# A change to a kernel

A Trainium2 kernel in raw Bass. Each change is traced through the code before it is run; then its result is given, and at the end why.

## The inputs

From the reference program:

~~~python
D_MODEL = 1024
BATCH = 1
SEQ = 512
DEPTH = 2
HEAD_DIM = 64
N_HEADS_MIX = D_MODEL // HEAD_DIM
H_MOBA = N_HEADS_MIX // 4
H_NSA = N_HEADS_MIX // 2
H_SB = N_HEADS_MIX - H_MOBA - H_NSA
D_MIX = N_HEADS_MIX * HEAD_DIM
ROT_DIM = HEAD_DIM // 4
ROPE_THETA = 500000.0
Q_BLOCK = 128
MOBA_BLOCK = 256
MOBA_TOPK = 3
NSA_KV_HEADS = 2
NSA_GROUP = H_NSA // NSA_KV_HEADS
NSA_CMP_LEN = 32
NSA_CMP_STRIDE = 16
NSA_CMP_HIDDEN = 256
NSA_SLC_BLOCK = 64
NSA_SLC_TOPN = 16
NSA_WINDOW = 512
NSA_FORCE_SCORE = 1e4
MEM_TOKENS = 256
X_HEADS = 4
X_HEAD_DIM = D_MODEL // X_HEADS
D_FF = 2816
CONV_WIDTH = 3
MAX_POS_OFFSET = 4096
EPS = 1e-6
NEG = -1e30
PROJ_SIZES = (H_MOBA * HEAD_DIM,) * 3 + (H_NSA * HEAD_DIM,) + (NSA_KV_HEADS * HEAD_DIM,) * 6 + (3 * H_NSA,) + (H_SB * HEAD_DIM,) * 3
D_PROJ = sum(PROJ_SIZES)
kernel_name = 'hybrid_moba_nsa_stickbreaking_block'
~~~

The reference program's inputs, by name, type and shape:

~~~text
x: float32 [1, 512, 1024]
mem: float32 [1, 256, 1024]
positions: int32 [1, 512]
norm_mix_pre: float32 [2, 1024]
norm_mix_post: float32 [2, 1024]
w_in: float32 [2, 1024, 2840]
w_out: float32 [2, 1024, 1024]
cmp_pe_k: float32 [2, 32, 64]
cmp_pe_v: float32 [2, 32, 64]
cmp_wk1: float32 [2, 2048, 256]
cmp_wk2: float32 [2, 256, 64]
cmp_wv1: float32 [2, 2048, 256]
cmp_wv2: float32 [2, 256, 64]
norm_x_pre: float32 [2, 1024]
norm_x_post: float32 [2, 1024]
norm_mem: float32 [2, 1024]
x_wq: float32 [2, 1024, 1024]
x_wk: float32 [2, 1024, 1024]
x_wv: float32 [2, 1024, 1024]
x_wo: float32 [2, 1024, 1024]
norm_ffn_pre: float32 [2, 1024]
norm_ffn_post: float32 [2, 1024]
ffn_w_up: float32 [2, 1024, 5632]
ffn_conv_w: float32 [2, 3, 2816]
ffn_conv_b: float32 [2, 2816]
ffn_w_down: float32 [2, 2816, 1024]
~~~

## The kernel

This version passes the check below. Parts that the changes do not touch are left out, as marked.

~~~python
import numpy as np
import concourse.bass as bass
from concourse import mybir
from contextlib import ExitStack
F32 = mybir.dt.float32
F32R = mybir.dt.float32r
I32 = mybir.dt.int32
ACT = mybir.ActivationFunctionType
ALU = mybir.AluOpType
AX = mybir.AxisListType
P = 128
D = 1024
S = 512
T = S // P
# ... lines 15 to 18 left out
FF = 2816
NF = FF // P
# ... lines 21 to 24 left out
CMPP = 32
# ... lines 26 to 32 left out
U_SEVEN, SEVENS = 40, 18
# ... lines 34 to 36 left out
GROUPS = [(0, "moba"), (1, "moba"), (6, "sb"), (2, "sel"), (2, "cmp"), (2, "win"), (3, "sel"), (3, "cmp"), (3, "win"),
# ... lines 38 to 111 left out
    half, k = divmod(p, KD)
    return ((1, 2, 3), (2, 3, 6))[half][k % 3] if inst else (2, 4)[half] + p % 4
def pieces_ahead(inst):
    return 3 if inst else 4
# ... lines 116 to 122 stand in the diff
        return 7 * w + 7 if w < SEVENS - 1 else 7 * w + 6
    i = PARTS.index(part)
    return i if w == 0 else 7 * w - 1 + (i + 1 if i else 0)
def part_at(place):
    for w in range(SEVENS):
# ... lines 128 to 132 left out
def plain_before(n):
    if n > 2 * UNITS:
        return 2 * (UNITS - SEVENS) + plain_before(n - 2 * UNITS)
    return n if n <= 2 * U_SEVEN else max(2 * U_SEVEN, n - 2 * SEVENS)
# ... lines 137 to 139 left out
    def __init__(self, sem, per_layer, start=0):
        self.sem, self.per_layer, self.start, self.seen = sem, per_layer, start, 0
    def at(self, l, n):
        return l * self.per_layer + (n + self.start)
def build(nc, x, mem, positions, norm_mix_pre, norm_mix_post, w_in, w_out, cmp_pe_k, cmp_pe_v,
# ... lines 145 to 148 left out
    with ctx:
        place = [(nc.sbuf_base + 63) // 64 * 64]
        def region(nbytes):
            at = place[0]
            place[0] += (nbytes + 31) // 32 * 32
            assert place[0] <= nc.sbuf_usable_end, place
            return at
        def view(name, shape, dt, offset):
            return nc.alloc_sbuf_tensor_at(name, shape, dt, offset=offset)
        def new(name, shape, dt=F32):
            return view(name, shape, dt, region(int(np.prod(shape[1:])) * 4))
        raw = new("raw", [P, RING, UW])
        w_hi = new("w_hi", [P, RING, UW], F32R)
        WL = region(RING * UW * 4)
# ... lines 163 to 165 left out
        X = region(2 * KD * S * 4 + CMPP * 4)
        a_hi = view("a_hi", [P, KD, S], F32R, X)
        a_lo = view("a_lo", [P, KD, S], F32R, X + KD * S * 4)
        qT = view("qT", [P, 8, S], F32, X)
        kT = view("kT", [P, 4, S], F32, X + KD * S * 4)
        nsa_kT = view("nsa_kT", [P, CMPP + 2 * S], F32, X + (KD + 4) * S * 4)
        cprobT = view("cprobT", [P, 2, 2, P], F32, X + (KD + 6) * S * 4 + CMPP * 4)
        vc_tiles = view("vc_tiles", [P, T, 2, HD], F32, X + (KD + 7) * S * 4 + CMPP * 4)
        Y = region(T * NPROJ * 4)
# ... lines 175 to 178 left out
        xq_hi = view("xq_hi", [P, KD, S], F32R, Y + 16384)
        xk_hi = view("xk_hi", [P, KD, MEM], F32R, Y + 32768)
        gain_row = view("gain_row", [P, D], F32, Y + 40960)
        gT = view("gT", [P, NF, S], F32, Y)
        up_hi = [view(f"up_hi{i}", [P, UW], F32R, Y + at) for i, at in enumerate((16384, 8192))]
        up_lo = [view(f"up_lo{i}", [P, UW], F32R, Y + at) for i, at in enumerate((24576, 32768))]
        R = region(T * D * 4)
        rows = view("rows", [P, T, D], F32, R)
        oT = view("oT", [P, KD, S], F32, R)
        xq_lo = view("xq_lo", [P, KD, S], F32R, R)
# ... lines 189 to 195 left out
        V = region(1024)
        vec_rows = view("vec_rows", [P, 2, P], F32, V)
        keep_16 = view("keep_16", [P, 256], F32, V)
        vec_a, vec_b = vec_rows[:, 0, :], vec_rows[:, 1, :]
# ... lines 200 to 206 stand in the diff
        xkT = view("xkT", [P, KD, MEM], F32, W + 16384)
        xk_lo = view("xk_lo", [P, KD, MEM], F32R, W + 16384)
        m_hi = view("m_hi", [P, KD, MEM], F32R, W + 24576)
        xb, xb_hi, xb_lo = ([view(f"{name}{i}", [P, 16 * 62], dt, W + 3968 * (3 * i + j)) for i in range(2)]
                            for j, (name, dt) in enumerate((("xb", F32), ("xb_hi", F32R), ("xb_lo", F32R))))
        mem_rows = view("mem_rows", [P, 2, D], F32, W + 24576)
        squares = view("squares", [P, D], F32, W)
# ... lines 214 to 228 stand in the diff
        keep_15 = new("keep_15", [P, 256])
        ident = new("ident", [P, P])
        causal = new("causal", [P, S + 8])
        cmp_mask = new("cmp_mask", [P, T, CMPP])
        cmp_valid = new("cmp_valid", [P, T])
        vecs = new("vecs", [P, 152])
# ... lines 235 to 252 left out
        banks = ctx.enter_context(nc.psum_tensor("banks", [P, 8 * 512], F32))
        def bank(b, n=512, at=0, rows_=P):
            return banks[0:rows_, b * 512 + at:b * 512 + at + n]
        signals = {}
        def signal(name, per_layer, start=0):
            s = Signal(ctx.enter_context(nc.semaphore(name)), per_layer, start)
            signals[name] = s
            return s
        def plain(name):
            return ctx.enter_context(nc.semaphore(name))
# ... lines 263 to 269 left out
        hi_made = signal("hi_made", 2 * (UNITS - SEVENS))
        lo_made = signal("lo_made", 2 * (UNITS - SEVENS), 2 * RING)
# ... lines 272 to 364 left out
        part_spent = signal("part_spent", 3 + 6 * SEVENS)
        part_summed = signal("part_summed", 4 * SEVENS)
        piece_hi = signal("piece_hi", 6 * SEVENS)
        piece_lo = signal("piece_lo", 6 * SEVENS)
        part_22_hi = signal("part_22_hi", SEVENS)
# ... lines 370 to 376 stand in the diff
        gT_done = signal("gT_done", NF)
        g_hi = signal("g_hi", 12)
        g_lo = signal("g_lo", 12)
        made = {}
        def inc(ins, s, n=1):
            made[id(s)] = made.get(id(s), 0) + n
            return ins.then_inc(s.sem, n)
# ... lines 384 to 438 left out
        def wait_spent(eng, l, w, part):
            if part == "22":
                wait_unit(eng, l, U_SEVEN + w)
            else:
                eng.wait_ge(part_spent.sem, part_spent.at(l, 3 + nth(PARTS, w, part)))
        def wait_place(eng, l, w, part):
# ... lines 445 to 447 left out
            elif old < -1:
                eng.wait_ge(part_spent.sem, part_spent.at(l, old + 5))
            elif old == -1:
                wait_unit(eng, l, U_SEVEN - 1)
            else:
                wait_spent(eng, l, *part_at(old))
        def column(w, b):
# ... lines 455 to 465 stand in the diff
            return v[:, 4 * i:4 * i + 4, 256 * j:256 * j + 256]
        def place_free(u):
            return u - 1 if 2 <= u < 4 or U_UP + 2 <= u < U_UP + 4 else u + 1
# ... lines 469 to 510 left out
        def wait_cols(eng, l, done, n, u, m):
            if m == 0:
                eng.wait_ge(done.sem, done.at(l, n + 1))
# ... lines 514 to 526 left out
        def s_bank(i, hp, n, at=0):
            return bank(2 * (scored(i) % 2) + hp, n, at)
        def keys(row, n, extra=0):
            if row < 4:
                return kT[:, row, 0:n]
            at = CMPP + S * (row - 4)
# ... lines 533 to 574 left out
        def block_dst(j):
            kind, row = BLOCKS[j]
            return (qT[:, row, :], HD ** -0.5) if kind == "q" else (keys(row, S), 1.0)
        def down_parts(k, n=1):
            if k < 4:
                return first_hi[:, k:k + n, :], first_lo[:, k:k + n, :]
# ... lines 581 to 583 left out
        def _(sp):
# ... lines 585 to 592 left out
            sp.dma_start(pos_i[0:NCMP, 4:5],
                         positions[:, 16:S].rearrange("b (j c) -> (b j) c", c=16)[:, 15:16], allow_slow_non_contiguous=True).then_inc(pro_pos, 16)
            sp.dma_start(h[:, 2:4], x_tiles[:, 2:4]).then_inc(pro_x2, 16)
            for l in range(DEPTH):
# ... lines 597 to 599 left out
                for u in range(0 if l else 2, UNITS):
                    if U_SEVEN + 2 <= u < U_SEVEN + SEVENS + 2:
# ... lines 602 to 625 left out
        def _(pool):
            def link(ins, n):
                ins.then_inc(pro_pool, 1)
                pool.wait_ge(pro_pool, n)
# ... lines 630 to 643 left out
            pool.tensor_copy(causal[:, S - P:S], stage[:, 1, :]).then_inc(pro_pool, 1)
# ... lines 645 to 648 left out
            pool.memset(causal[:, 0:S - P], 0.0).then_inc(pro_pool, 1)
            pool.memset(causal[:, S:S + 8], NEG).then_inc(pro_pool, 1)
            pool.memset(den[:], 0.0).then_inc(pro_const, 1)
            for l in range(DEPTH):
# ... lines 653 to 701 left out
                def part_low(w, part):
                    u = U_SEVEN + w
                    pool.wait_ge(piece_hi.sem, piece_hi.at(l, nth(HI_PARTS, w, part)))
                    hi, lo = part_of(w_hi, w, part), part_of(w_lo, w, part)
                    if part in ("11", "12"):
                        src = quarter(u, part == "12", 0)
                    elif part == "s4":
                        src = s4_sum[:]
                    else:
                        src = part_of(w_sum, w, part)
# ... lines 712 to 766 left out
        def _(act):
            count = [0]
            def link(ins):
                count[0] += 1
                ins.then_inc(act_chain, 1)
                act.wait_ge(act_chain, count[0])
# ... lines 773 to 787 left out
            for l in range(DEPTH):
                def cast_halves(n):
                    plain_units = UNITS - SEVENS
                    while next_half[0] < min(2 * plain_units * l + plain_before(n), 2 * plain_units * DEPTH):
# ... lines 792 to 794 left out
                        if (half if at_l == 0 and u == 0 else not half):
                            act.wait_ge(raw_landed[u % RING], landed(at_l, u))
                            if u == U_DOWN:
                                wait_spent(act, at_l, SEVENS - 1, "s1")
# ... lines 799 to 808 left out
                if l == 0:
                    act.wait_ge(pro_raw, 16)
                    act.activation(hi_half(0, 0)[:, 0], raw_half(0, 0)[:, 0], ACT.Copy).then_inc(pro_cast, 1)
# ... lines 812 to 879 left out
                def block_copy(j):
                    act.wait_ge(blk_psum.sem, blk_psum.at(l, 8 + j + 1))
                    dst, scale = block_dst(j)
# ... lines 883 to 914 left out
                def copy_o(m, done, n):
                    act.wait_ge(done.sem, done.at(l, n))
                    inc(act.activation(oT[:, m, :], bank(6), ACT.Copy), oT_done)
                def exponentials(i):
                    if KIND[i] == "sb":
# ... lines 920 to 922 left out
                        link(act.activation(both(i), both(i), ACT.Exp, scale=-1.0))
                        inc(act.activation(both(i), both(i), ACT.Ln, bias=1.0), sb_l)
                    else:
                        for hp in range(2):
# ... lines 927 to 929 left out
                            inc(act.activation(probs(i, hp), s_bank(i, hp, item_keys(i), key_at(i)), ACT.Exp, scale=-1.0,
# ... lines 931 to 934 left out
                def copy_T(i):
# ... lines 936 to 938 left out
                    if KIND[i] == "cmp":
                        if m >= 4:
                            act.wait_ge(pv.sem, pv.at(l, LAST[GROUPS.index((m - 2, "cmp"))] + 1))
                        inc(act.activation(cprobT[:, m % 2], bank(4, 2 * P).rearrange("p (h q) -> p h q", h=2), ACT.Copy), copied_act)
                    elif KIND[i] == "sb":
                        wait_pT(act, l, i)
                        inc(act.activation(pT(i), bank(4, 1024).rearrange("p (h x) -> p h x", h=2)[:, :, 0:n], ACT.Exp), copied_act)
                    else:
                        wait_pT(act, l, i)
                        inc(act.activation(pT(i)[:, 0], bank(4, n), ACT.Copy), copied_act)
                def xk_copy(n):
                    wait_cols(act, l, xk_psum, n // 2, U_XK + n // 2, n % 2)
                    inc(act.activation(xkT[:, n, :], bank(7, MEM, MEM * (n % 2)), ACT.Copy), xk_ready)
                def o_parts(j):
                    act.wait_ge(oT_done.sem, oT_done.at(l, max(OT_ORDER.index(2 * j), OT_ORDER.index(2 * j + 1)) + 1))
                    inc(act.activation(a_hi[:, 2 * j:2 * j + 2, :], oT[:, 2 * j:2 * j + 2, :], ACT.Copy), o_hi)
                for i in range(STEPS + 1):
# ... lines 956 to 971 left out
                    if i == 0:
                        inc(act.activation(gates[:], proj[:, :, NG:NG + 24], ACT.Exp, scale=-1.0), gated)
# ... lines 974 to 984 left out
                inc(act.activation(xk_hi[:], xkT[:], ACT.Copy), xk_hi_made)
# ... lines 986 to 990 left out
                for b in range(4):
                    wait_xv(act, l, b)
                    inc(act.activation(xv_hi[:, b // 2, 512 * (b % 2):512 * (b % 2) + 512], bank(b), ACT.Copy), xv_hi_made)
# ... lines 994 to 996 left out
                def xq_part(m):
                    wait_cols(act, l, xq_psum, m // 2, U_XQ + m // 2, m % 2)
                    inc(act.activation(xq_hi[:, m, :], bank(m % 4), ACT.Copy, scale=256 ** -0.5), xq_hi_made)
# ... lines 1000 to 1013 left out
                def copy_xT(i):
# ... lines 1015 to 1018 left out
                    inc(act.activation(xpT_hi[:, head % 2, :, P * t:P * t + P],
                                       bank(4 - i % 2, MEM).rearrange("p (m q) -> p m q", m=2), ACT.Copy), xpT_hi_made)
                for i in range(XEARLY, XSTEPS + 1):
# ... lines 1022 to 1027 left out
                    if i - 1 in XPIECES:
                        j = XPIECES[i - 1]
                        act.wait_ge(xo_psum.sem, xo_psum.at(l, j + 1))
                        inc(act.activation(a_hi[:, j, :], bank(5 + j % 3), ACT.Copy), xo_hi)
# ... lines 1032 to 1047 left out
                def g_parts(i):
                    k = down_pieces(i)
                    act.wait_ge(gT_done.sem, gT_done.at(l, k[-1] + 1))
                    if k[0] >= 4:
                        act.wait_ge(unit_used.sem, unit_used.at(l, U_DOWN if k[0] < 12 else U_DOWN + (k[-1] - 8) // 2 + 2))
                    inc(act.activation(down_parts(k[0], len(k))[0], gT[:, k[0]:k[-1] + 1, :], ACT.Copy), g_hi)
                def gelu_of(f):
# ... lines 1055 to 1061 stand in the diff
                        act.wait_ge(tok_3_summed.sem, tok_3_summed.at(l, 1))
                    else:
                        act.wait_ge(tok_summed.sem, tok_summed.at(l, min(i, 2) + 1))
                    if i == 3:
                        wait_unit(act, l, U_SEVEN - 1)
                    inc(act.activation(tok_hi[i][:], tok_sum[i][:], ACT.Copy), tok_hi_made)
                def part_high(w, part):
                    u = U_SEVEN + w
                    if part in ("11", "12", "22"):
                        act.wait_ge(raw_landed[u % RING], landed(l, u))
                        src = quarter(u, part != "11", part == "22")
                    else:
                        act.wait_ge(part_summed.sem, part_summed.at(l, nth(SUMS, w, part)))
                        src = s4_sum[:] if part == "s4" else part_of(w_sum, w, part)
                    wait_place(act, l, w, part)
                    ins = act.activation(part_of(w_hi, w, part), src, ACT.Copy)
                    inc(ins, part_22_hi if part == "22" else piece_hi)
                def keep_first(w):
                    wait_spent(act, l, w, "11")
# ... lines 1081 to 1097 stand in the diff
                gelu_of(1)
                token_high(2)
                gelu_of(2)
                for part in HI_PARTS[:4]:
                    part_high(0, part)
                gelu_of(3)
                for part in HI_PARTS[4:]:
                    part_high(0, part)
                token_high(3)
                for w in range(SEVENS):
                    after_value, more = w % 2 == 1, w + 1 < SEVENS
                    if after_value:
                        tap(w - 1, 0)
                    keep_first(w)
                    part_high(w, "22")
                    if more:
# ... lines 1114 to 1134 stand in the diff
                    g_parts(i)
                    cast_to(U_DOWN + i + 1)
                cast_to(UNITS + 1)
                post_sum(2, 0)
# ... lines 1139 to 1141 left out
                if l == DEPTH - 1:
# ... lines 1143 to 1148 left out
                    link(act.activation(est[:, 35:36], sums[:, 35:36], ACT.Ln, scale=1.0 / D, bias=est[:, 36:37]))
                    inc(act.activation(est[:, 35:36], est[:, 35:36], ACT.Exp, scale=-0.5), post_est)
# ... lines 1151 to 1153 left out
        def _(dve):
            count = [0]
            def link(ins):
                count[0] += 1
                ins.then_inc(dve_chain, 1)
                dve.wait_ge(dve_chain, count[0])
            dve.memset(eps_t[:], EPS)
            dve.memset(pos_i[:, 4:5], 0).then_inc(pro_dve, 1)
            def newton(c, n=1, step=1):
                s, e, y = (v[:, c:c + step * (n - 1) + 1:step] for v in (sums, est, rstd))
                link(dve.tensor_scalar(s, s, -0.5 / D, -0.5 * EPS, ALU.mult, ALU.add))
                link(dve.tensor_tensor(y, e, e, ALU.mult))
                link(dve.tensor_tensor(y, y, s, ALU.mult))
                return dve.scalar_tensor_tensor(y, y, 1.5, e, ALU.add, ALU.mult)
            def newton_one(c):
                s, e, y = (v[:, c:c + 1] for v in (sums, est, rstd))
                link(dve.tensor_scalar(s, s, -0.5 / D, -0.5 * EPS, ALU.mult, ALU.add))
                link(dve.tensor_scalar(y, e, e, s, ALU.mult, ALU.mult))
                return dve.tensor_scalar(y, y, 1.5, e, ALU.add, ALU.mult)
            def rope(dst, cs, sn, tmp):
# ... lines 1174 to 1179 left out
                return dve.tensor_tensor(x2, tmp[2], tmp[3], ALU.add)
            def tables():
# ... lines 1182 to 1190 left out
                link(dve.tensor_scalar(turns[:, 1, :], ang[:, 0, :], inv, 0.25, ALU.mult, ALU.add))
                big = 12582912.0
                link(dve.tensor_scalar(turns[:], turns[:], big, None, ALU.add))
# ... lines 1194 to 1197 left out
                for c in (c1, c2, c3):
                    link(dve.scalar_tensor_tensor(ang[:], turns[:], -c, ang[:], ALU.mult, ALU.add))
                link(dve.tensor_scalar(ang[:, 1, :], ang[:, 1, :], float(np.pi / 2), None, ALU.add))
                dve.tensor_scalar(ang[:], ang[:], 3.1415925, -3.1415925, ALU.min, ALU.max).then_inc(pro_rope, 1)
            dve.memset(sums[:], 0.0).then_inc(h_done.sem, T)
            for l in range(DEPTH):
                def lo_parts(pieces):
                    for k in pieces:
                        dve.wait_ge(aT_hi.sem, aT_hi.at(l, ROWS_AT[1] + k + 1))
                        inc(dve.scalar_tensor_tensor(a_lo[:, k, :], bank(4 + k % 4), vecs[:, 8 + k:9 + k],
                                                     a_hi[:, k, :].bitcast(F32), ALU.mult, ALU.subtract), aT_lo)
                def add_post(post, t, gain, l=l, between=lambda: None):
                    m = banks[:, 1024 * t:1024 * t + 1024]
# ... lines 1211 to 1215 left out
                    inc(dve.tensor_tensor(h[:, t, :], m, h[:, t, :], ALU.add), h_done)
# ... lines 1217 to 1228 left out
                def lo_pieces(inst, pieces):
                    for p in pieces:
                        gain = (0, 8, 24)[inst] + p % KD
                        dve.wait_ge(aT_hi.sem, aT_hi.at(l, ROWS_AT[inst] + p + 1))
                        inc(dve.scalar_tensor_tensor(row_piece(a_lo, p), row_piece_psum(inst, p), vecs[:, gain:gain + 1],
# ... lines 1234 to 1270 left out
                def compressor_sums(i):
                    for g in range(2):
                        for a in range(2):
                            pp = slice(64 * a, 64 * a + 64)
                            src = banks[pp, 512 * (2 * i + g):512 * (2 * i + g) + 512].rearrange("p (j r) -> p r j", r=16)
                            dst = xb[i][pp, :].rearrange("p (q g j) -> p q g j", q=16, g=2)
                            for half in range(2):
                                q = slice(8 * half, 8 * half + 8)
                                pe = vecs[pp, 32 + 16 * i + 8 * half:40 + 16 * i + 8 * half].unsqueeze(2).broadcast_to([64, 8, NCMP])
                                ins = dve.tensor_tensor(dst[:, q, g, :], src[:, a:16:2, half:half + NCMP], pe, ALU.add)
# ... lines 1281 to 1284 left out
                def block_copy(j):
                    dve.wait_ge(blk_psum.sem, blk_psum.at(l, 8 + j + 1))
                    dst, scale = block_dst(j)
# ... lines 1288 to 1297 left out
                def compressed(step):
                    i, part = divmod(step, 2)
                    b = (0, 7)[i]
                    if part == 0:
# ... lines 1302 to 1306 left out
                        src = bank(b, 256).rearrange("p (c j) -> p c j", c=2)[:, :, 0:62].rearrange("p c (g j) -> p c g j", g=2)
# ... lines 1308 to 1312 left out
                    else:
                        dve.wait_ge(cmp2_psum.sem, cmp2_psum.at(l, i + 1))
                        src = bank(b, 128, 256).rearrange("p (g d) -> p g d", g=2)
# ... lines 1316 to 1366 left out
                def row_max(i):
                    n = item_keys(i)
                    g, t = ITEMS[i]
                    if KIND[i] == "cmp":
                        dve.wait_ge(cmp_kept.sem, cmp_kept.at(l, (T - 1) * upto(("cmp",), i + 1)))
                        src = cmp_scores(GROUPS[g][0])
                        inc(dve.tensor_reduce(c_max[:], src, AX.X, ALU.max), cmp_maxed)
                        return
                    dve.wait_ge(qk.sem, qk.at(l, scored(i) + 1))
                    if beside(i):
                        k = 2 if t == T - 2 else 1
                        src = s_bank(i, 0, 1024).rearrange("p (h x) -> p h x", h=2)[:, :, 0:k * CMPP].rearrange("p h (t j) -> p h t j", j=CMPP)
                        mask = cmp_mask[:, t:t + k, :][:, ::-1, :].unsqueeze(1).broadcast_to([P, 2, k, CMPP])
                        inc(dve.tensor_tensor(cmp_scores(GROUPS[g][0])[:, :, t:t + k, :][:, :, ::-1, :], src, mask, ALU.add), cmp_kept)
                    if KIND[i] == "sb":
                        if sb_at(i) > 2:
                            dve.wait_ge(sb_d.sem, sb_d.at(l, sb_at(i) - 2))
                        src = s_bank(i, 0, 1024).rearrange("p (h x) -> p h x", h=2)[:, :, 0:n]
                        strict = causal[:, S + 1 - n:S + 1].unsqueeze(1).broadcast_to([P, 2, n])
                        inc(dve.tensor_tensor(zb(i), src, strict, ALU.add), zcopied)
                    else:
                        for hp in range(2):
                            x = s_bank(i, hp, n, key_at(i))
                            inc(dve.tensor_tensor_reduce(x, x, causal[:, S - n:S], -1.0, 3.0e38, ALU.add, ALU.min,
                                                         stat(neg_max, i, hp)), maxed)
                def row_sum(i):
                    if KIND[i] == "cmp":
                        dve.wait_ge(cmp_exped.sem, cmp_exped.at(l, cmp_at(i)))
                        link(dve.tensor_reduce(c_den[:], cprobs(i), AX.X, ALU.add))
                        inc(dve.reciprocal(c_den[:], c_den[:]), cmp_summed)
                    elif KIND[i] == "sb":
                        dve.wait_ge(relued.sem, relued.at(l, sb_at(i)))
                        dve.wait_ge(sb_l.sem, sb_l.at(l, sb_at(i)))
                        for hp in range(2):
                            p = probs(i, hp)
                            ins = dve.tensor_tensor_scan(p[:, ::-1], rb(i)[:, hp, ::-1], p[:, ::-1], 0.0, ALU.add, ALU.add)
# ... lines 1403 to 1489 left out
                def g_rest(i):
# ... lines 1491 to 1493 left out
                    inc(dve.tensor_tensor(part_lo, gT[:, k[0]:k[-1] + 1, :], part_hi.bitcast(F32), ALU.subtract), g_lo)
                def gate(f):
                    dve.wait_ge(gelued.sem, gelued.at(l, f + 1))
                    jp, b = divmod(f, 2)
                    if jp < 2:
                        wait_cols(dve, l, up_psum, 2 * jp + 1, U_UP + 2 * jp + 1, b)
                        inc(dve.tensor_tensor(gT[:, f, :], gel[:, f % 3, :], bank(up_bank(jp, 1) + b), ALU.mult), gT_done)
# ... lines 1501 to 1522 stand in the diff
                    part = lambda v, i, j: tokens_of(v, i, j).bitcast(F32)
                    spare = tok_spare[0][:]
                    dve.tensor_tensor(tok_sum[0][:], part(a_hi, 0, 1), part(a_hi, 0, 0), ALU.subtract)
                    link(dve.tensor_tensor(spare, part(a_lo, 0, 1), part(a_lo, 0, 0), ALU.subtract))
                    inc(dve.tensor_tensor(tok_sum[0][:], tok_sum[0][:], spare, ALU.add), tok_summed)
                    for n, i, j in ((1, 1, 1), (3, 1, 0)):
                        before = tok_sum[(n - 1) // 2]
                        dve.wait_ge(tok_summed.sem, tok_summed.at(l, 1 + n // 2))
                        link(dve.tensor_tensor(tok_sum[n][:], part(a_hi, i, j), before[:], ALU.subtract))
                        inc(dve.tensor_tensor(tok_sum[n][:], tok_sum[n][:], part(a_lo, i, j), ALU.add), tok_summed)
                def token_low(i):
                    dve.wait_ge(tok_hi_made.sem, tok_hi_made.at(l, i + 1))
                    inc(dve.tensor_tensor(tok_lo[i][:], tok_sum[i][:], tok_hi[i][:].bitcast(F32), ALU.subtract), tok_lo_made)
                def part_sum(w, part):
                    u = U_SEVEN + w
                    dst = s4_sum[:] if part == "s4" else part_of(w_sum, w, part)
                    s1, s2 = (part_of(w_sum, w, p) for p in ("s1", "s2"))
                    if part == "s4":
                        if w:
                            dve.wait_ge(piece_lo.sem, piece_lo.at(l, nth(PARTS, w - 1, "s4")))
                    else:
                        wait_place(dve, l, w, part)
                    if part == "s1":
                        dve.wait_ge(raw_landed[u % RING], landed(l, u))
                        ins = dve.tensor_tensor(dst, quarter(u, 0, 1), quarter(u, 1, 1), ALU.add)
                    elif part == "s2":
                        dve.wait_ge(part_summed.sem, part_summed.at(l, nth(SUMS, w, "s1")))
                        ins = dve.tensor_tensor(dst, s1, quarter(u, 0, 0), ALU.subtract)
                    elif part == "s4":
                        dve.wait_ge(part_summed.sem, part_summed.at(l, nth(SUMS, w, "s2")))
                        ins = dve.tensor_tensor(dst, quarter(u, 1, 0), s2, ALU.subtract)
# ... lines 1554 to 1559 left out
                def keep_sixth(w):
                    wait_spent(dve, l, w, "s2")
                    dve.wait_ge(kept_1.sem, kept_1.at(l, w + 1))
                    inc(dve.tensor_tensor(keep_16[:], half_bank(w, "c21"), keep_1[:, w % 2, :], ALU.add), kept_16)
                def keep_fifth(w):
                    wait_spent(dve, l, w, "s1")
                    inc(dve.tensor_tensor(keep_15[:], half_bank(w, "c12"), keep_1[:, w % 2, :], ALU.add), kept_15)
# ... lines 1567 to 1580 stand in the diff
                conv_taps(0)
                token_low(0)
                token_low(1)
                conv_taps(1)
                gate(0)
                gate(1)
                conv_taps(2)
# ... lines 1588 to 1590 left out
                part_sum(0, "s3")
                gate(2)
                gate(3)
                for w in range(SEVENS):
# ... lines 1595 to 1599 left out
                    if w == 0:
                        dve.wait_ge(tok_hi_made.sem, tok_hi_made.at(l, 4))
                        inc(dve.tensor_tensor(tok_lo[3], tok_sum[3][:], tok_hi[3].bitcast(F32), ALU.subtract), tok_lo_made)
                    keep_sixth(w)
                    if w + 1 < SEVENS:
                        part_sum(w + 1, "s1")
                        part_sum(w + 1, "s2")
# ... lines 1607 to 1616 stand in the diff
                columns(SEVENS - 1, 0)
                make_21(SEVENS - 1)
                columns(SEVENS - 1, 1)
                for i in range(3, 12):
# ... lines 1621 to 1624 left out
                if l == DEPTH - 1:
                    dve.wait_ge(tail_sums, 1)
                    dve.tensor_scalar(est[:, 36:37], sums[:, 34:35], 1.0 / D, EPS, ALU.mult, ALU.add).then_inc(tail_bias, 1)
                    dve.tensor_scalar(est[:, 37:38], sums[:, 34:35], -0.5 / D, -0.5 * EPS, ALU.mult, ALU.add)
# ... lines 1629 to 1633 left out
                    link(dve.tensor_scalar(sums[:, 35:36], sums[:, 35:36], -0.5 / D, est[:, 37:38], ALU.mult, ALU.add))
                    link(dve.tensor_scalar(y, e, e, sums[:, 35:36], ALU.mult, ALU.mult))
                    link(dve.tensor_scalar(y, y, 1.5, e, ALU.add, ALU.mult))
                    dve.scalar_tensor_tensor(h[:, 3, 0:512], bank(6), y, h[:, 3, 0:512], ALU.mult, ALU.add).then_inc(tail_h, 1)
                    inc(dve.scalar_tensor_tensor(h[:, 3, 512:D], bank(7), y, h[:, 3, 512:D], ALU.mult, ALU.add), h_done)
# ... lines 1639 to 1641 left out
        def _(pe):
# ... lines 1643 to 1663 left out
            for l in range(DEPTH):
# ... lines 1665 to 1751 left out
                def block_transpose(b, src):
                    for t in range(T):
                        ins = pe.transpose(bank(b, P, P * t), src(t), ident[:])
                    inc(ins, blk_psum)
                def head_block(j):
                    kind, row = BLOCKS[j]
                    col = BLOCK_COL[kind][row]
                    if j >= 5:
                        done = blk_act if (j - 3) % 2 == 0 else blk_dve
                        pe.wait_ge(done.sem, done.at(l, (j - 3) // 2 + 1))
# ... lines 1762 to 1840 left out
                for c in range(1, 6):
                    for kh in range(2):
# ... lines 1843 to 1876 left out
                        for t, half in [(t, half) for half in range(2) for t in range(T)] if first else [(t, half) for t in range(T) for half in range(2)]:
                            if (c, kh, t, half) == (2, 0, 2, 0):
                                pe.wait_ge(vecs_ready.sem, vecs_ready.at(l, 2))
                            if c >= 2 and kh == 0 and half == 0:
                                done = proj_act if t < 2 else proj_dve
                                pe.wait_ge(done.sem, done.at(l, 2 * (c - 2) + t % 2 + 1))
# ... lines 1883 to 2050 left out
                def cols_gemm(u, b, done, inst=None, ahead=None):
                    hi, lo = unit(u)
                    for m in range(2):
# ... lines 2054 to 2064 left out
                        inc(ins, (done, unit_used)[m])
# ... lines 2066 to 2130 left out
                for half in range(2):
                    tokens = slice(256 * half, 256 * half + 256)
                    for j in range(2):
# ... lines 2134 to 2136 left out
                        for m in range(2):
                            for k in range(KD):
# ... lines 2139 to 2148 left out
                                ins = three(bank(up_bank(0, j) + m, 256, 256 * half), hi[:, k, mm], lo[:, k, mm],
# ... lines 2150 to 2152 left out
                cols_gemm(U_UP + 2, up_bank(1, 0), up_psum)
                hi, lo = unit(U_UP + 3)
                for k in range(KD):
                    if k == 4:
                        rest(U_UP + 3)
                    for m in range(2):
                        mm = slice(P * m, P * m + P)
                        ins = three(bank(up_bank(1, 1) + m), hi[:, k, mm], lo[:, k, mm], a_hi[:, k, :], a_lo[:, k, :], k == 0, k == KD - 1)
# ... lines 2161 to 2164 left out
                def product(w, part, name, mv_hi, mv_lo, first=False):
                    st_hi, st_lo = part_of(w_hi, w, part), part_of(w_lo, w, part)
                    for k in range(4):
                        ins = three(half_bank(w, name), st_hi[:, k, :], st_lo[:, k, :], mv_hi[:, k, :], mv_lo[:, k, :],
                                    first and k == 0, k == 3, True)
                    inc(ins, unit_used if part == "22" else part_spent)
                def product_4(w):
                    pe.wait_ge(part_22_lo.sem, part_22_lo.at(l, w + 1))
                    pe.wait_ge(made_22.sem, made_22.at(l, w + 1))
                    if w == 0:
                        pe.wait_ge(tok_lo_made.sem, tok_lo_made.at(l, 3))
                    product(w, "22", "c21", tok_hi[3], tok_lo[3])
# ... lines 2177 to 2188 stand in the diff
                    pe.wait_ge(piece_lo.sem, piece_lo.at(l, nth(PARTS, w, "11")))
                    product(w, "11", "c11", tokens_of(a_hi, 0, 0), tokens_of(a_lo, 0, 0), True)
                    if w:
                        product_4(w - 1)
                    if w == 0:
                        pe.wait_ge(tok_lo_made.sem, tok_lo_made.at(l, 2))
                    pe.wait_ge(piece_lo.sem, piece_lo.at(l, nth(PARTS, w, "s2")))
                    wait_banks(w, "c21")
                    product(w, "s2", "c21", tok_hi[1], tok_lo[1], True)
                    pe.wait_ge(piece_lo.sem, piece_lo.at(l, nth(PARTS, w, "s1")))
                    wait_banks(w, "c12")
                    product(w, "s1", "c12", tok_hi[0], tok_lo[0], True)
                    pe.wait_ge(piece_lo.sem, piece_lo.at(l, nth(PARTS, w, "12")))
                    pe.wait_ge(kept_1.sem, kept_1.at(l, w + 1))
                    product(w, "12", "c11", tokens_of(a_hi, 1, 0), tokens_of(a_lo, 1, 0))
                    pe.wait_ge(piece_lo.sem, piece_lo.at(l, nth(PARTS, w, "s3")))
                    pe.wait_ge(kept_16.sem, kept_16.at(l, w + 1))
                    if w == 0:
                        pe.wait_ge(tok_3_lo_made.sem, tok_3_lo_made.at(l, 1))
                    product(w, "s3", "c21", tok_hi[2], tok_lo[2])
                    pe.wait_ge(piece_lo.sem, piece_lo.at(l, nth(PARTS, w, "s4")))
                    pe.wait_ge(kept_15.sem, kept_15.at(l, w + 1))
# ... lines 2211 to 2221 stand in the diff
                if id(s) in made:
                    assert made[id(s)] == DEPTH * s.per_layer, [n for n in signals if signals[n] is s] + [made[id(s)]]
_INS = ["x", "mem", "positions", "norm_mix_pre", "norm_mix_post", "w_in", "w_out", "cmp_pe_k", "cmp_pe_v",
# ... lines 2225 to 2227 left out
def kernel(**inputs):
# ... lines 2229 to 2236 left out
    out = nc.dram_tensor("out_dram", (1, S, D), F32, kind="ExternalOutput").ap()
# ... lines 2238 to 2240 left out
~~~

## The check

Each version is built for the chip and then run in the instruction-level simulator with its race detector on. The run must end, and the outputs must be finite and agree with the reference within bounds. A version can fail by a data race, a semaphore race, a deadlock, NaN or inf, wrong values, a read of memory that it has not written, or a refusal by the build. The simulator fills memory that was never written with NaN and refuses most reads of bytes that still belong to an earlier tile.

## Change 1, to the kernel above

~~~diff
--- before.py
+++ after.py
@@ -116,7 +116,7 @@
 def up_bank(jp, half):
     return 2 * jp + 4 * half
 PARTS = ("11", "s2", "s1", "12", "s3", "s4")
-HI_PARTS = ("11", "s1", "s2", "12", "s3", "s4")
+HI_PARTS = ("11", "s1", "s2", "12", "s4", "s3")
 SUMS = ("s1", "s2", "s4", "s3")
 def place_of(w, part):
     if part == "22":
@@ -200,7 +200,7 @@
         M = region(2 * D * 4)
         m_lo = view("m_lo", [P, KD, MEM], F32R, M)
         gain_row_ffn = view("gain_row_ffn", [P, D], F32, M)
-        W = region(32768)
+        W = region(32768 + 32)
         probT = view("probT", [P, 2, 2, S], F32, W)
         early = view("early", [P, 2560], F32, W + 8192)
         relu_z = view("relu_z", [P, 2, 2, S], F32, W + 8192)
@@ -214,15 +214,15 @@
         xprob = view("xprob", [P, XPROBS, MEM], F32, W)
         xpT_hi = view("xpT_hi", [P, 2, 2, S], F32R, W + XPROBS * MEM * 4)
         xpT_lo = view("xpT_lo", [P, 2, 2, S], F32R, W + 24576)
-        conv = view("conv", [P, 3, S], F32, W)
-        gel = view("gel", [P, 3, S], F32, W + 3 * S * 4)
-        first_hi = view("first_hi", [P, 4, S], F32R, W + 6 * S * 4)
-        first_lo = view("first_lo", [P, 4, S], F32R, W + 10 * S * 4)
+        conv = view("conv", [P, 3, S + 2], F32, W)
+        gel = view("gel", [P, 3, S], F32, W + 3 * S * 4 + 32)
+        first_hi = view("first_hi", [P, 4, S], F32R, W + 6 * S * 4 + 32)
+        first_lo = view("first_lo", [P, 4, S], F32R, W + 10 * S * 4 + 32)
         stage = view("stage", [P, 5, P], F32, W)
         end = region(4096)
-        keep_1 = view("keep_1", [P, 2, 256], F32, W + 28672)
-        s4_sum = view("s4_sum", [P, 4, P], F32, W + 30720)
-        tok_sum = [view(f"tok_sum{i}", [P, 4, 256], F32, W + 6 * S * 4 + 4096 * i) for i in range(4)]
+        keep_1 = view("keep_1", [P, 2, 256], F32, W + 28672 + 32)
+        s4_sum = view("s4_sum", [P, 4, P], F32, W + 30720 + 32)
+        tok_sum = [view(f"tok_sum{i}", [P, 4, 256], F32, W + 6 * S * 4 + 32 + 4096 * i) for i in range(4)]
         tok_hi = [view(f"tok_hi{i}", [P, 4, 256], F32R, at) for i, at in enumerate((R, R + 8192, M + 4096))] + [a_hi[:, 0:4, 256:512]]
         tok_lo = [view(f"tok_lo{i}", [P, 4, 256], F32R, at) for i, at in enumerate((R + 4096, R + 12288, end))] + [a_lo[:, 0:4, 256:512]]
         tok_spare = [view(f"tok_spare{i}", [P, 4, 256], F32, at) for i, at in enumerate((R + 4096, end))]
@@ -370,7 +370,6 @@
         part_22_lo = signal("part_22_lo", SEVENS)
         kept_1, kept_16, kept_15, made_22, made_21, made_12 = (
             signal(n, SEVENS) for n in ("kept_1", "kept_16", "kept_15", "made_22", "made_21", "made_12"))
-        made_11 = signal("made_11", SEVENS // 2)
         tapped = signal("tapped", SEVENS)
         conved = signal("conved", NF)
         gelued = signal("gelued", NF)
@@ -455,11 +454,8 @@
             return 4 + 2 * (w // 2) + b
         def half_bank(w, name):
             return bank(4 * (w % 2) + ("c11", "c12", "c21", "c22").index(name), 256)
-        def tokens_done(w, name):
-            if w % 2:
-                return half_bank(w, name)
-            at = 256 * (name in ("c12", "c22"))
-            return gT[:, column(w, name in ("c21", "c22")), at:at + 256]
+        def column_bank(half, b):
+            return halves(banks[:, 2048 * half + 1024 * b:2048 * half + 1024 * b + 1024])[:, :, 0:256]
         def halves(v):
             return v.rearrange("p (i t) -> p i t", i=2)
         def tokens_of(v, i, j):
@@ -1055,7 +1051,7 @@
                     act.wait_ge(conved.sem, conved.at(l, f + 1))
                     if f >= 3:
                         act.wait_ge(gT_done.sem, gT_done.at(l, f - 2))
-                    inc(act.activation(gel[:, f % 3, :], conv[:, f % 3, :], ACT.Gelu_apprx_tanh,
+                    inc(act.activation(gel[:, f % 3, :], conv[:, f % 3, 0:S], ACT.Gelu_apprx_tanh,
                                        bias=vecs[:, 130 + f:131 + f]), gelued)
                 def token_high(i):
                     if i == 2:
@@ -1081,17 +1077,11 @@
                     if w >= 2:
                         act.wait_ge(made_21.sem, made_21.at(l, w - 1))
                     inc(act.activation(keep_1[:, w % 2, :], half_bank(w, "c11"), ACT.Copy), kept_1)
-                def make_11(w):
-                    wait_spent(act, l, w, "12")
-                    inc(act.activation(tokens_done(w, "c11"), half_bank(w, "c11"), ACT.Copy), made_11)
                 def tap(w, b):
                     f = column(w, b)
-                    if b == 0:
-                        act.wait_ge(made_11.sem, made_11.at(l, w // 2 + 1))
-                        act.wait_ge(made_12.sem, made_12.at(l, w + 1))
-                    else:
-                        act.wait_ge(made_21.sem, made_21.at(l, w + 1))
-                    inc(act.activation(conv[:, f % 3, :], gT[:, f, :], ACT.Copy, scale=vecs[:, 108 + f:109 + f]), tapped)
+                    done = made_21 if b else made_12
+                    act.wait_ge(done.sem, done.at(l, w + 1))
+                    inc(act.activation(halves(conv[:, f % 3, 0:S]), column_bank(0, b), ACT.Copy, scale=vecs[:, 108 + f:109 + f]), tapped)
                 token_high(0)
                 token_high(1)
                 gelu_of(0)
@@ -1114,21 +1104,19 @@
                         part_high(w + 1, "11")
                     if after_value:
                         tap(w - 1, 1)
+                    elif w:
+                        gelu_of(column(w - 1, 1))
                     if more:
                         for part in ("s1", "s2", "12"):
                             part_high(w + 1, part)
                     if after_value:
                         gelu_of(column(w, 0))
                     if more:
+                        part_high(w + 1, "s4")
                         part_high(w + 1, "s3")
-                    if after_value:
-                        gelu_of(column(w, 1))
-                    else:
-                        make_11(w)
-                    if more:
-                        part_high(w + 1, "s4")
                     if w in (10, 12, 14):
                         g_parts((w - 10) // 2)
+                gelu_of(NF - 1)
                 cast_to(U_DOWN + 1)
                 act.preload_act_table_set("natural_log_exp_and_others")
                 for i in range(3, 12):
@@ -1501,22 +1489,23 @@
                     else:
                         dve.wait_ge(made_21.sem, made_21.at(l, 2 * jp - 2 - (1 - b)))
                         dve.wait_ge(made_12.sem, made_12.at(l, 2 * jp - 2))
-                        src = banks[:, 1024 * (2 + b):1024 * (2 + b) + 1024].rearrange("p (i t) -> p i t", i=2)[:, :, 0:256]
-                        inc(dve.tensor_tensor(halves(gT[:, f, :]), halves(gel[:, f % 3, :]), src, ALU.mult), gT_done)
+                        inc(dve.tensor_tensor(halves(gT[:, f, :]), halves(gel[:, f % 3, :]), column_bank(1, b), ALU.mult), gT_done)
                 def conv_taps(f):
                     jp, b = divmod(f, 2)
-                    src = bank(up_bank(jp, 0) + b) if jp < 2 else gT[:, f, :]
                     cv = conv[:, f % 3, :]
                     wcol = lambda i: vecs[:, 64 + 22 * i + f:65 + 22 * i + f]
                     if jp < 2:
+                        src = halves(bank(up_bank(jp, 0) + b))
                         wait_cols(dve, l, up_psum, 2 * jp, U_UP + 2 * jp, b)
                         if f >= 3:
                             dve.wait_ge(gelued.sem, gelued.at(l, f - 2))
-                        link(dve.tensor_scalar(cv, src, wcol(2), None, ALU.mult))
+                        link(dve.tensor_scalar(halves(cv[:, 0:S]), src, wcol(2), None, ALU.mult))
                     else:
+                        src = column_bank(0, b)
                         dve.wait_ge(tapped.sem, tapped.at(l, f - 3))
-                    link(dve.scalar_tensor_tensor(cv[:, 1:S], src[:, 0:S - 1], wcol(1), cv[:, 1:S], ALU.mult, ALU.add))
-                    inc(dve.scalar_tensor_tensor(cv[:, 2:S], src[:, 0:S - 2], wcol(0), cv[:, 2:S], ALU.mult, ALU.add), conved)
+                    later = [halves(cv[:, i:i + S]) for i in range(3)]
+                    link(dve.scalar_tensor_tensor(later[1], src, wcol(1), later[1], ALU.mult, ALU.add))
+                    inc(dve.scalar_tensor_tensor(later[2], src, wcol(0), later[2], ALU.mult, ALU.add), conved)
                 def token_sums():
                     dve.wait_ge(aT_hi.sem, aT_hi.at(l, 40))
                     dve.wait_ge(aT_lo.sem, aT_lo.at(l, 40))
@@ -1567,14 +1556,14 @@
                 def make_22(w):
                     wait_spent(dve, l, w, "s3")
                     dve.wait_ge(kept_15.sem, kept_15.at(l, w + 1))
-                    inc(dve.tensor_tensor(tokens_done(w, "c22"), half_bank(w, "c21"), keep_15[:], ALU.add), made_22)
+                    inc(dve.tensor_tensor(half_bank(w, "c22"), half_bank(w, "c21"), keep_15[:], ALU.add), made_22)
                 def make_12(w):
                     wait_spent(dve, l, w, "s4")
                     dve.wait_ge(kept_16.sem, kept_16.at(l, w + 1))
-                    inc(dve.tensor_tensor(tokens_done(w, "c12"), half_bank(w, "c12"), keep_16[:], ALU.add), made_12)
+                    inc(dve.tensor_tensor(half_bank(w, "c12"), half_bank(w, "c12"), keep_16[:], ALU.add), made_12)
                 def make_21(w):
                     wait_spent(dve, l, w, "22")
-                    inc(dve.tensor_tensor(tokens_done(w, "c21"), half_bank(w, "c21"), keep_1[:, w % 2, :], ALU.add), made_21)
+                    inc(dve.tensor_tensor(half_bank(w, "c21"), half_bank(w, "c21"), keep_1[:, w % 2, :], ALU.add), made_21)
                 def columns(w, b):
                     (gate if w % 2 else conv_taps)(column(w, b))
                 token_sums()
@@ -1607,10 +1596,11 @@
                     keep_fifth(w)
                     if w + 1 < SEVENS:
                         part_sum(w + 1, "s4")
+                    make_22(w)
+                    if w + 1 < SEVENS:
                         part_sum(w + 1, "s3")
                     if w:
                         columns(w - 1, 1)
-                    make_22(w)
                     if w in (10, 12, 14):
                         g_rest((w - 10) // 2)
                 make_12(SEVENS - 1)
@@ -2177,12 +2167,8 @@
                 def wait_banks(w, name):
                     if w < 2:
                         done, n = (conved, gT_done)[w], {"c11": 1, "c12": 2, "c21": 3}[name]
-                    elif w % 2:
-                        done, n = gT_done, column(w - 2, name == "c21") + 1
-                    elif name == "c11":
-                        done, n = made_11, w // 2
                     else:
-                        done, n = (made_12 if name == "c12" else made_21), w - 1
+                        done, n = (conved, gT_done)[w % 2], column(w - 2, name == "c21") + 1
                     pe.wait_ge(done.sem, done.at(l, n))
                 for w in range(SEVENS):
                     wait_banks(w, "c11")
@@ -2211,11 +2197,9 @@
                     product(w, "s4", "c12", tokens_of(a_hi, 1, 1), tokens_of(a_lo, 1, 1))
                 product_4(SEVENS - 1)
                 def down_bank(i, b):
-                    if i == 0 and b == 0:
-                        pe.wait_ge(made_11.sem, made_11.at(l, SEVENS // 2))
-                        pe.wait_ge(made_21.sem, made_21.at(l, SEVENS - 1))
-                    elif i == 0 and b in (4, 6):
-                        pe.wait_ge(gT_done.sem, gT_done.at(l, NF - 1 if b == 4 else NF))
+                    if i == 0 and b % 2 == 0:
+                        done = gT_done if b >= 4 else conved
+                        pe.wait_ge(done.sem, done.at(l, NF if b % 4 else NF - 1))
                 rows_gemm(U_DOWN, 12, 2, lambda i: pe.wait_ge(g_lo.sem, g_lo.at(l, i + 1)), down_bank,
                           last_half=(lambda: first_pieces(l + 1)) if l + 1 < DEPTH else None)
             for s in signals.values():
~~~

### Trace

1. The hunks, in order.
- `HI_PARTS`: "s4" now precedes "s3".
- `W` grows by 32 bytes. `conv` rows go from 512 to 514 floats. `gel`, `first_hi`, `first_lo`, `keep_1`, `s4_sum` and `tok_sum` move up 32 bytes.
- `made_11` and `tokens_done` go; `column_bank(half, b)` comes.
- ACT: Gelu reads `conv[..., 0:S]`; `make_11` goes; `tap` reads PSUM; the odd-column Gelu and s3/s4 casts move.
- DVE: `gate` uses `column_bank(1, b)`; `conv_taps` writes shifted 512-wide windows; `make_22/12/21` write PSUM for all w; `make_22` moves earlier.
- PE: `wait_banks` and `down_bank` get new waits.

2. `HI_PARTS`. ACT primes with `HI_PARTS[:4]` and `[4:]`, and the loop issues 11, s1, s2, 12, s4, s3, which is the new list. `piece_hi.at(l, nth(HI_PARTS, w, part))` therefore counts s4 as fifth and s3 as sixth in a seven. The consumer `part_low` waits by the same list. DVE sums in `SUMS` order s1, s2, s4, s3, so the new cast order follows the sums. Six increments per w match `6 * SEVENS`. Closed.

3. Layout in W. conv takes 3·514·4 = 6168 bytes, and gel starts at 6176. gel runs to 12320, where first_hi and tok_sum0 begin. first_hi ends at 20512 and first_lo at 28704; tok_sum3 ends at 28704 too. keep_1 is 28704–30752 and s4_sum 30752–32800, exactly the enlarged region. No new overlap. Growth is 32 bytes; the total cannot be formed from the printed lines.

4. Column geometry. `column_bank(half, b)` starts at 2048·half + 1024·b, two banks, first 256 columns of each. For half 0: b=0 gives banks 0 and 1 (c11, c12), b=1 gives banks 2 and 3 (c21, c22). `half_bank` for even w places c11..c22 in banks 0..3, and for odd w in 4..7. The names match, and the c22 bank is written by `make_22`.

5. Do the shifted windows compute the same convolution? `later[i]` is columns i to i+511, split 256/256, and `src` is the two token halves, so output t+i gets src[t] across the half boundary. Tokens 510 and 511 spill into columns 512 and 513, which Gelu never reads. Window 2 ends at 514, the row's end, so no neighbour slot is touched.

6. Who wrote columns 512–513 before the first `later[1]` read? They lie at W+2048, W+4104 and W+6160. `xprob` `[P, XPROBS, MEM]` starts at W with 1024-byte slots, so slots 2, 4 and 6 cover them if XPROBS is at least 7. Its softmax writes and XPROBS are left out; `squares` and `probT` also cover some or all of the bytes. These are raw views without tile ownership, so stale finite values suffice and stay in unread columns. Later trips: column f−3's write increments `conved`; ACT's Gelu f−3 waits on it, then tap f increments `tapped`, on which DVE waits. That orders the same-engine reread. For f=3 the wait is `gelued` at 1, equally ordered.

7. Is c11 final when `tap(w, 0)` reads it without `made_11`? It waits `made_12` at w+1. `make_12` waits for s4 spent; PE issues 12 into c11 before s4. The Trainium skill's TensorE page says matmuls complete in program order, so c11 is final. For b=1, `made_21` follows product 22, and `product_4` waits `made_22`; c21 and c22 are both final.

8. Bank reuse. PE at even w≥2 waits `conved` at `column(w-2, ...)+1`. w=2: c11 and c12 need 5, i.e. conv_taps(4); c21 needs 6. w=16: column(14,0)=18, so 19, then 20. conv_taps itself waited on the ACT tap, so both readers are finished. c22 is written by DVE after s3 spent, which follows s2's `conved` wait. At w=0, c22 is bank 3, last read by conv_taps(3): ACT runs `gelu_of(3)`, which waits for conved 4, before casting s4 and s3, so `make_22(0)` follows. The PSUM page's warning is a collision on bank × quadrant: ACT tap on banks 2 and 3 and DVE conv_taps on 0 and 1 are in disjoint banks; PE on odd w is in banks 4–7.

9. In-place `make_12`/`make_21` have one PSUM tensor input and an SBUF keep, with F32 output. In `conv_taps` in0 is PSUM and in1 is SBUF. VectorE may take one PSUM tensor, and fp32 writes are allowed. The tap's ACT operand is a three-dimensional pattern with matching shape. Legal.

10. Gelu order and counts. Before the loop: 0–3. Odd w gives column(w,0): 4, 6, …, 20. Even w from 2 to 16 gives column(w−1,1): 5, …, 19. After the loop: 21. The order is 4, 5, 6, …, 21; 22 increments equal NF. Tap f overwrites slot f%3 after Gelu f−3 on the same queue: tap(7) in w=3 follows Gelu 4 in w=1. tapped gets 9·2 = 18 = SEVENS.

11. Deadlock? Even w=2: Gelu 5 waits conved 6, from `columns(0, 1)` at the end of DVE trip 1, after `make_22(1)` and `part_sum(2, "s3")`. These need s3(1) spent; its cast is in ACT trip 0. Tap(0,1) runs in ACT trip 1 on `made_21(0)`, made by DVE after PE's `product_4(0)` in trip 1. DVE lines that place make_12 and columns(w−1, 0) are left out; the printed tail order make_12, columns 0, make_21, columns 1 fits. Gate(5) in DVE trip 2 needs Gelu 5, issued before anything in ACT trip 2 that needs it. Gelu 21 waits gT_done 20, gate(19) in DVE trip 16, and conved 22 in trip 17. No cycle. ACT's s3 cast waits on `make_22(w)`, which needs s3(w), cast a trip earlier.

12. Down projection. b=0 waits conved 21, b=2 conved 22, b=4 gT_done 21, b=6 gT_done 22. The highest columns are 20 in banks 0, 1, 4, 5 and 21 in 2, 3, 6, 7: correct. conved 22 also implies the taps. The order of calls inside `rows_gemm` is left out; the old code already relied on 0, 4 and 6. The Gelu table preload comes after Gelu 21.

13. Weighing. The riskiest new access is the read of conv columns 512–513, unwritten by conv itself; earlier W users write those bytes and Gelu's `0:S` ignores them. The next is ACT reading c11 without `made_11`, closed by `make_12`'s s4 wait. No printed line leads to a failure; the residue is the hidden XPROBS and the 32 bytes of space. The forecast is a pass.

Verdict before the run: it passes the check (chance of passing: 84 in 100).

### Result

The version read memory that it had not written, or went out of bounds.

~~~text
RuntimeError: Attempt to read data for sbuf tensor conv_104 (id: 61) accessed memory that's potentially conflicting with
  - xprob_101 (line 157, 
~~~

## Trying a fix

The message is cut after `xprob_101 (line 157,`. Line 157 belongs to xprob and is the allocation inside `view`; it names no failing instruction. The read is of `conv_104`, over bytes still held by xprob, an earlier view at W. In `conv_taps(0)` the first `tensor_scalar` writes only `cv[:, 0:S]`, columns 0 to 511. The next line reads `later[1]`, columns 1 to 512, as its addend. Column 512 was never written through conv; `later[2]` adds column 513. `later = [halves(cv[:, i:i + S]) ...]` set this off. Step 6 wrongly let stale bytes suffice. Each slot's two columns need a conv write in each layer, ordered after xprob's use and before the read. `conv_taps` for f below 3, after `wait_cols`, supplies that; later columns reuse those slots.

~~~diff
--- before.py
+++ after.py
@@ -1500,4 +1500,6 @@
                         if f >= 3:
                             dve.wait_ge(gelued.sem, gelued.at(l, f - 2))
+                        if f < 3:
+                            link(dve.memset(cv[:, S:S + 2], 0.0))
                         link(dve.tensor_scalar(halves(cv[:, 0:S]), src, wcol(2), None, ALU.mult))
                     else:
~~~

Columns 512 and 513 of all three slots now belong to conv in each layer before either shifted addition reads them. `link` orders the memset before those reads, and its own counter enters no per-layer total. `wait_cols` already guards the first conv write against earlier users of W, and should guard these bytes too. No space is added. The remaining risk is a race or value fault further on, hidden by this early stop; the bank waits traced above hold, so a pass is likely. Chance of passing: 83 in 100.

The patched version passed the check.

The run confirms that writing columns 512 and 513 through `conv` lets this version pass the check; it was not run on a chip. The patch removes the refusal of the read and does no more: it only quiets the check. No used value changes, because Gelu reads `conv[:, f % 3, 0:S]`. It keeps the whole change and adds three linked memsets per layer on DVE. That `wait_cols` orders them after every earlier user of W rests partly on left-out lines.

## Why change 1 failed

The deciding rule is the stated check, a refusal of most reads of bytes that still belong to an earlier tile, which here applies to raw views too. Before the change, the in-place taps stayed in `cv[:, 1:S]` and `cv[:, 2:S]`, inside what the first tap had written. By the code only the checker objects: the taps are elementwise and the pads feed no used value.

The trace in hindsight. Step 6 found the place and closed it wrongly: "These are raw views without tile ownership, so stale finite values suffice and stay in unread columns." That the checker tracks no owner for such views was assumed. The check's text says the simulator "refuses most reads of bytes that still belong to an earlier tile", and two named views based at W are two tensors on the same bytes. Under that rule a write through the earlier name is not the cure.

Step 5's point, that Gelu never reads the pads, is correct, but it concerns results rather than the read rule; the columns that step 6 calls unread are read by the shifted additions. Step 13 repeats the mistake with "earlier W users write those bytes". Its "No printed line leads to a failure" is false: the printed line that reads `later[1]` does. The patched version leaves the byte sums of step 3 and the counts of steps 8 and 10 as they were, and they recount correctly.

Step 11 has one slip, which does not bear on the failure: `gT_done.at(l, f - 2)` with f = 21 waits for a count of 19, the increment of gate(18), and not for 20 and gate(19). The wait is met earlier than the trace says, so its finding of no cycle is not weakened. Step 12 misnames the preload after Gelu 21: the printed line loads `natural_log_exp_and_others`, not the Gelu table; its place after Gelu 21 is as stated.

To carry over. When a read is widened into padding of a view that shares bytes with an earlier tensor, check that the padding was written under the new name before its first read, even if no result uses it.
